# A change to a kernel

A Trainium2 kernel in raw Bass. Each change is traced through the code before it is run; then its result is given, and at the end why.

## The inputs

From the reference program:

~~~python
D_MODEL = 1024
BATCH = 1
SEQ = 256
DEPTH = 2
GRID_W = 64
CHUNK = 128
EPS = 1e-6
MIX_WIDTH = D_MODEL
RET_HEADS = 8
RET_DH = (MIX_WIDTH // 2) // RET_HEADS
RET_WIDTH = RET_HEADS * RET_DH
ROPE_BASE = 10000.0
NA_HEADS = 8
NA_DH = (MIX_WIDTH // 2) // NA_HEADS
NA_WIDTH = NA_HEADS * NA_DH
NA_WIN_R = 8
NA_WIN_C = 16
NA_QBLK = 16
AB_IN_DIM = 4 * RET_WIDTH + 3 * NA_WIDTH
SSD_INNER = 2 * D_MODEL
SSD_HEADDIM = 64
SSD_HEADS = SSD_INNER // SSD_HEADDIM
SSD_GROUPS = 4
SSD_HPG = SSD_HEADS // SSD_GROUPS
SSD_STATE = 128
SSD_CONV = 5
SSD_XBC = SSD_INNER + 2 * SSD_GROUPS * SSD_STATE
SSD_IN_DIM = SSD_INNER + SSD_XBC + 2 * SSD_HEADS
FFN_DIM = 2816
FFN_CONV = 3
N_EVEN = (DEPTH + 1) // 2
N_ODD = DEPTH // 2
DEPTH_2 = 1
HEAD_DIM = 64
MOBA_HEADS = 8
NSA_HEADS = 8
NSA_GROUPS = 2
NSA_HPG = NSA_HEADS // NSA_GROUPS
N_HEADS_TOTAL = MOBA_HEADS + NSA_HEADS
MOBA_WIDTH = MOBA_HEADS * HEAD_DIM
NSA_WIDTH = NSA_HEADS * HEAD_DIM
NSA_KV_WIDTH = NSA_GROUPS * HEAD_DIM
def setup_inputs(seed=0):
    out = dict(first_inputs(seed))
    for name, value in second_inputs(seed + 1).items():
        if name != "x":
            out[name + "_2"] = value
    return out
def setup_inputs(seed=0):
    import zlib
    import numpy as np
    out = dict(_drawn_inputs(seed))
    spreads = {}
    factors = {'c_conv_b': 3.436,
     'norm_w_2': 5.67,
     'q_norm_a_2': 8.0,
     'k_norm_a_2': 8.0,
     'q_norm_b_2': 8.0,
     'k_norm_cmp_2': 8.0,
     'k_norm_sel_2': 8.0,
     'k_norm_win_2': 8.0,
     'cmp_pos_k_2': 8.0,
     'cmp_w1_k_2': 4.325,
     'cmp_w2_k_2': 4.534,
     'cmp_pos_v_2': 8.0,
     'rel_bias_2': 3.754}
    for name, (base, spread) in spreads.items():
        noise = np.random.default_rng([zlib.crc32(name.encode()), seed]).standard_normal(out[name].shape)
        drawn = base * np.exp(spread * noise) if base else spread * noise
        out[name] = jnp.asarray(drawn.astype(out[name].dtype))
    for name, factor in factors.items():
        out[name] = (out[name] * factor).astype(out[name].dtype)
    return out
~~~

## The kernel

This version passes the check below. Parts that the changes do not touch are left out, as marked.

~~~python
from contextlib import ExitStack
import numpy as np
import concourse.bass as bass
from concourse import mybir
ALU = mybir.AluOpType
ACT = mybir.ActivationFunctionType
F32 = mybir.dt.float32
F32R = mybir.dt.float32r
AXX = mybir.AxisListType.X
P = 128
S = 256
NT = S // P
D = 1024
KD = D // P
# ... lines 15 to 27 left out
NRAW, NHI, NLO = 4, 3, 3
# ... lines 29 to 38 left out
    def done(self, family, key=0, by=1):
        s = self.sem(family)
        self.count[family] += by
        assert (family, key) not in self.marks or by == 16, (family, key)
        self.marks[(family, key)] = self.count[family]
        return s, by
    def at(self, family, key=0):
        s = self.sem(family)
        if self.known is None:
            return s, max(1, self.marks.get((family, key), 1))
        return s, self.known[(family, key)]
# ... lines 50 to 54 left out
def shape_constants():
    i = np.arange(P)
    ident = np.eye(P)
# ... lines 58 to 70 left out
    nm = np.where((kc[None] >= c0) & (kc[None] < c0 + 16), 0.0, NEG)
# ... lines 72 to 79 left out
    at, n = {}, 0
    for name, a in parts:
        at[name] = (n, n + a.shape[1])
# ... lines 83 to 112 left out
def build(nc, I, out, known):
    ctx = ExitStack()
    with ctx:
        C = Counts(nc, ctx, known)
        done, at = C.done, C.at
        def sb(name, shape, dt=F32):
            return ctx.enter_context(nc.sbuf_tensor(name, shape, dt))
        PS = ctx.enter_context(nc.psum_tensor("PS", [P, 8, 512], F32))
        x = sb("x", [P, NT, D])
        hn = sb("hn", [P, NT, D])
        Th = sb("Th", [P, 16, S], F32R)
        Tl = sb("Tl", [P, 16, S], F32R)
# ... lines 125 to 151 left out
        ident = cc("ident")
        def col(name, j=0):
            c = col_at[name] + j
            return cols[:, c:c + 1]
        slots, slot_no = [], {}
# ... lines 157 to 224 left out
        for a, nm in enumerate(("GA", "GB")):
            for n in range(2):
                tm((nm, n), w2, GM + D * a + 512 * n)
        for nm, w in (("YA", I["w_branch_a_2"][0]), ("YB", I["w_branch_b_2"][0])):
# ... lines 229 to 236 left out
        hi_of = lambda n: whi[split_no[n] % NHI]
        lo_of = lambda n: wlo[split_no[n] % NLO]
        def split_at(n, step):
            return split[min(split_no[n] + step, len(split) - 1)]
        def view(a, *shape):
            n = int(np.prod(shape))
            v = A[:, a:a + n]
            if len(shape) == 2:
                v = v.rearrange("p (a b) -> p a b", a=shape[0])
            elif len(shape) == 3:
                v = v.rearrange("p (a b c) -> p a b c", a=shape[0], b=shape[1])
            return v
        rqk = [view(1024 * i, NT, 512) for i in range(2)]
        nabias = view(0, NH, 6 * GW)
        rv, rg, nv = (view(3072 + 1024 * i, NT, 512) for i in range(3))
# ... lines 252 to 300 left out
        kcT = view(13952, 32)
        w2c = view(13984, 2, 2, DH)
        gb = view(14240, NT, 24)
        gbr = gpost[0:24, 512:768]
        cpr = view(14288, NT, P)
        cpt = view(14544, NT, P)
# ... lines 307 to 312 stand in the diff
        negs = A[0:16, 7552:7936]
        relb = A[0:32, 7936:7952]
        t5r = A[0:16, 13600:13984]
        chain = {}
        def link(eng, name, ins):
# ... lines 318 to 324 stand in the diff
            return at("w_lo_v" if n in by_vector else "w_lo", n)
        def xbc_bank(g, j):
            return (3, 2, 2 if g else 1)[j]
        sums_before, kept_before = {}, {}
        for g in range(SG):
            b = slot_no[(("bc", g + 1), 0)] if g + 1 < SG else slot_no[("mo1", 0)]
# ... lines 331 to 335 left out
        def norm_bank(l):
            return 0 if l in (2, 4) else 4
# ... lines 338 to 346 left out
        def _(sp):
# ... lines 348 to 377 left out
            for n, (parts, width) in enumerate(slots):
# ... lines 379 to 386 left out
                if n == slot_no[("nv", 0)]:
                    sp.wait_ge(*at("na_rows"))
                    sp.wait_ge(*at("turned", ("rk", 3)))
# ... lines 390 to 397 left out
                if n >= NRAW:
                    sp.wait_ge(*(at("w_used", n - NRAW) if n - NRAW in whole else low(n - NRAW)))
                    if n == NRAW:
                        sp.wait_ge(*low_half(0))
# ... lines 402 to 412 left out
        def _(pool):
# ... lines 414 to 419 left out
            for n, (parts, width) in enumerate(slots):
# ... lines 421 to 427 left out
                if n >= NLO:
                    pool.wait_ge(*at("w_used", split_at(n, -NLO)))
                step = min(512, width // 2)
                for c in range(0 if n else width // 2, width, step):
# ... lines 432 to 434 left out
                    i = nc.gpsimd.tensor_tensor(lo_of(n)[:, c:e], raw[n % NRAW][:, c:e],
                                                hi_of(n)[:, c:e].bitcast(F32), ALU.subtract)
                    if n in halved and e == width // 2:
# ... lines 438 to 440 left out
        def _(pe):
            mm = nc.tensor.matmul
            def three(o, wh, wl, ah, al, first, last, moving_w):
                if moving_w:
                    mm(o, ah, wh, start=first, stop=False)
                    mm(o, ah, wl, start=False, stop=False)
                    return mm(o, al, wh, start=False, stop=last)
                mm(o, wh, ah, start=first, stop=False)
                mm(o, wh, al, start=False, stop=False)
                return mm(o, wl, ah, start=False, stop=last)
            def slot_tm(name, b0, kt0, first, last, ncol=512, nk=4, fresh=None, f0=None, mid=None, mid_at=None):
                n = slot_no[name]
                pe.wait_ge(*(low_half(n) if n in halved else low(n)))
                h, l = hi_of(n), lo_of(n)
                for k in range(nk):
                    if n in halved and k == nk // 2:
                        pe.wait_ge(*low(n))
                    if mid and k == (mid_at or nk // 2):
                        mid()
                    if fresh:
                        pe.wait_ge(*at("T_lo", (fresh, (kt0 % KD if f0 is None else f0) + k)))
                    for t in range(NT):
                        i = three(PS[:, b0 + t, 0:ncol], h[:, k * ncol:(k + 1) * ncol], l[:, k * ncol:(k + 1) * ncol],
                                  Th[:, kt0 + k, t * P:(t + 1) * P], Tl[:, kt0 + k, t * P:(t + 1) * P],
                                  first and k == 0, last and k == nk - 1, True)
                i.then_inc(*done("w_used", n))
            def block_tm(name, b0, fresh=None):
                slot_tm((name, 0), b0, 0, True, False, fresh=fresh)
                slot_tm((name, 1), b0, 4, False, True, fresh=fresh)
# ... lines 470 to 481 stand in the diff
                        i = three(PS[:, b, m * S:(m + 1) * S], h[:, c:c + P], l[:, c:c + P], Th[:, k, :], Tl[:, k, :],
                                  k == 0, k == KD - 1, False)
                if 1 in halves:
                    i.then_inc(*done("w_used", n))
            def slot_dn(name, ah, al, first, b0=4, mid=None, halves=(0, 1)):
                n = slot_no[name]
                if 0 in halves:
                    pe.wait_ge(*low(n))
                h, l = hi_of(n), lo_of(n)
                order = [(k, t, hf) for k in halves for t in range(NT) for hf in range(2)]
                for j, (k, t, hf) in enumerate(order):
                    if mid and j == 4:
                        mid()
                    c = k * D + hf * 512
                    i = three(PS[:, b0 + 2 * t + hf, :], h[:, c:c + 512], l[:, c:c + 512], ah(k, t), al(k, t),
                              first and k == 0, False, True)
                if 1 in halves:
                    i.then_inc(*done("w_used", n))
            def last_two(names, acts, ready, b0=4, mid=None, by_tile=None):
                ns = [slot_no[name] for name in names]
                for t in range(NT):
                    for s, n in enumerate(ns):
                        if t == 0:
                            pe.wait_ge(*low(n))
# ... lines 506 to 509 left out
                        h, l = hi_of(n), lo_of(n)
                        ah, al = acts[s]
                        for hf in range(2):
                            if mid and (t, s, hf) == (0, 0, 1):
                                mid()
                            for k in range(2):
                                c = k * D + hf * 512
                                i = three(PS[:, b0 + 2 * t + hf, :], h[:, c:c + 512], l[:, c:c + 512], ah(k, t), al(k, t),
# ... lines 518 to 520 left out
                        if t == NT - 1:
                            i.then_inc(*done("w_used", n))
            def tr(o, src, idn):
                return nc.tensor.transpose(o, src, idn)
            def to_T(name, src, nk, b0, k0=0):
                for k in range(k0, nk):
                    for t in range(NT):
                        i = tr(PS[:, b0 + k // 2, (k % 2) * S + t * P:(k % 2) * S + (t + 1) * P],
                               src[:, t, k * P:(k + 1) * P], ident)
                    i.then_inc(*done("turned", (name, k)))
            def warm(bank, n):
                for _ in range(n):
# ... lines 533 to 549 stand in the diff
                for k in range(KD):
                    if k % 4 == 0:
                        pe.wait_ge(*at("n_hn", (l, t, k // 4)))
                    i = tr(PS[:, norm_bank(l) + k // 2, (k % 2) * S + t * P:(k % 2) * S + (t + 1) * P],
                           hn[:, t, k * P:(k + 1) * P], ident)
                    if k % 2:
                        i.then_inc(*done("turned", (("n", l, t), k)))
            def first_block():
                tile_T(4, 0)
                for t in range(NT):
                    for hf in range(2):
                        n = slot_no[("qa", hf)]
                        if t == 0:
                            pe.wait_ge(*(low_half(n) if hf else low(n)))
                        h, w = hi_of(n), lo_of(n)
                        for k in range(4):
                            if (t, hf, k) == (0, 1, 2):
                                pe.wait_ge(*low(n))
                            if (t, hf, k) == (0, 1, 3):
                                tile_T(4, 1)
                            kk = 4 * hf + k
                            pe.wait_ge(*at("T_lo", (("n", 4, t), kk)))
                            i = three(PS[:, 4 + t, :], h[:, k * 512:(k + 1) * 512], w[:, k * 512:(k + 1) * 512],
# ... lines 573 to 578 stand in the diff
                for t in range(NT):
                    if t == 0:
                        pe.wait_ge(*low(nz))
                    h, w = hi_of(nz), lo_of(nz)
                    for k in range(4):
                        pe.wait_ge(*at("T_lo", (("n", 2, t), k)))
                        i = three(PS[:, 4 + t, :], h[:, k * 512:(k + 1) * 512], w[:, k * 512:(k + 1) * 512],
                                  Th[:, k, t * P:(t + 1) * P], Tl[:, k, t * P:(t + 1) * P], k == 0, False, True)
                    if t:
                        i.then_inc(*done("w_used", nz))
                    else:
                        pe.wait_ge(*low(nd))
                        pe.wait_ge(*at("x", (1, 1, 1)))
                    h, w = hi_of(nd), lo_of(nd)
                    for k in range(KD):
                        if (t, k) == (0, 6):
                            tile_T(2, 1)
                        pe.wait_ge(*at("T_lo", (("n", 2, t), k)))
                        i = three(PS[0:64, 6, t * P:(t + 1) * P], h[:, 64 * k:64 * k + 64], w[:, 64 * k:64 * k + 64],
                                  Th[:, k, t * P:(t + 1) * P], Tl[:, k, t * P:(t + 1) * P], k == 0, k == KD - 1, False)
                i.then_inc(*done("w_used", nd))
            def out_slot(name, j, kt, fresh, mid=None, halves=(0, 1)):
                pe.wait_ge(*at("T_lo", fresh))
                slot_dn((name, j), lambda k, t: Th[:, kt + k, t * P:(t + 1) * P],
                        lambda k, t: Tl[:, kt + k, t * P:(t + 1) * P], j == 0, 0, mid, halves)
            def out_last(name, n, kts, fresh=(), mid=None, by_tile=None):
                tiles = lambda T, kt: lambda k, t: T[:, kt + k, t * P:(t + 1) * P]
                last_two([(name, n - 2), (name, n - 1)], [(tiles(Th, kt), tiles(Tl, kt)) for kt in kts],
                         [("T_lo", f) for f in fresh], 0, mid, by_tile)
            def ffn(l):
                for i in range(FI + 1):
# ... lines 610 to 619 stand in the diff
                            pe.wait_ge(*at("f_alo", (l, j)))
                            slot_dn(("D", l, j), tiles(aTh, j % 2), tiles(aTl, j % 2), j == 0)
                pair = (FI - 2, FI - 1)
                last_two([("D", l, j) for j in pair], [(tiles(aTh, j % 2), tiles(aTl, j % 2)) for j in pair],
                         [("f_alo", (l, j)) for j in pair])
            pe.wait_ge(*at("load_ident"))
            pe.wait_ge(*at("load_mix0"))
            tr(PS[:, 0, 0:8], rowm, ident[0:8, 0:8]).then_inc(*done("mix0_T"))
            norm_T(0)
            pe.wait_ge(*at("mix0_col"))
            block_tm("rq", 0, ("n", 0))
            block_tm("rk", 2)
            pe.wait_ge(*at("lg"))
            pe.wait_ge(*at("load_rows"))
            for r in range(NR):
                i = tr(PS[:, 4 + r // 4, (r % 4) * P:(r % 4 + 1) * P], rowb[:, r, :], ident)
            i = tr(PS[:, 6, 0:8], rowb[0:8, NR, :], ident[0:8, 0:8])
# ... lines 637 to 639 left out
            pe.wait_ge(*read(("rq", 1)))
            block_tm("rv", 0)
            pe.wait_ge(*at("cols_act"))
            pe.wait_ge(*at("cols"))
            for a, nm in enumerate(("rq", "rk")):
                pe.wait_ge(*at("rope", (nm, 1)))
                to_T(nm, rqk[a], 4, 4 + 2 * a)
            pe.wait_ge(*read(("rk", 1)))
            slot_fm(("nq", 0), 2)
            pe.wait_ge(*at("rT", ("rq", 1)))
            pe.wait_ge(*at("rT", ("rk", 1)))
# ... lines 651 to 659 left out
            def ret_out(h):
                pe.wait_ge(*at("r_m", h))
                if h == 0:
                    pe.wait_ge(*read(("rv", 1)))
                for t in range(NT):
                    for s in range(NT):
                        a = (1 - s) * S + t * P
                        i = mm(PS[:, 6 + t, h * DH:(h + 1) * DH], msc[h % 2][:, a:a + P],
                               rv[:, s, h * DH:(h + 1) * DH], start=s == 0, stop=s == NT - 1)
                i.then_inc(*done("r_pv", h))
            for p in range(NH // 2):
                ret_scores(p)
                if p < 2:
                    slot_fm(("nq", 1), 3, halves=(p,))
                else:
                    if p == 2:
                        pe.wait_ge(*read(("rv", 1)))
                    slot_fm(("nk", 0), 0, halves=(p - 2,))
                ret_out(2 * p)
                ret_out(2 * p + 1)
            slot_fm(("nk", 1), 1)
            pe.wait_ge(*read(("nq", 1)))
            block_tm("rg", 2)
            def pairs(tag, heads, causal, hook):
                n = len(heads) // 2
                def turn(i):
# ... lines 686 to 688 left out
                    for t in range(NT):
                        for c in range(t + 1 if causal else NT):
                            o = tr(PS[:, 6, (2 * t + c) * P:(2 * t + c + 1) * P], sc[i % 2][:, t, c * P:(c + 1) * P], ident)
# ... lines 692 to 729 left out
            def na_value(hf):
                if hf == 0:
                    pe.wait_ge(*read(("nk", 1)))
                slot_tm(("nv", hf), 0, 4 * hf, hf == 0, hf == 1, mid=turn_ret if hf else None, mid_at=2)
# ... lines 734 to 736 left out
            def mo_first():
                pe.wait_ge(*read(("nv", 1)))
                pe.wait_ge(*at("T_lo", ("y0a", 3)))
# ... lines 740 to 744 left out
            pe.wait_ge(*read(("nk", 1)))
            pe.wait_ge(*at("gn_c", 1))
            pairs("na", [operands(h, nqT, nkT, h // 2, lambda c, h=h: nv[:, c, h * DH:(h + 1) * DH]) for h in range(NH)], False,
                  keyed({(0, "a"): (lambda: na_value(0),), (0, "b"): (lambda: na_value(1),), (1, "a"): (mo_first,),
                         (2, "a"): (lambda: out_slot("mo0", 1, 10, ("y0a", 3), halves=(0,)),),
# ... lines 750 to 756 stand in the diff
                if g == SG:
                    ssd_out(j, mid)
                elif j == 0:
                    if g >= 1:
                        pe.wait_ge(*at("c_cnv", (g - 1, 1)))
                    slot_fm((("bc", g), 0), xbc_bank(g, 2), mid=mid)
                elif j == 1:
                    if g >= 1:
                        pe.wait_ge(*at("c_cnv", (g - 1, 0)))
                    slot_fm((("xs", g), 0), 3, mid=mid)
                elif j == 2:
                    if g >= 1:
                        pe.wait_ge(*at("c_cnv", (g, 2)))
                    slot_fm((("xs", g), 1), 2, mid=mid)
                elif j == 3:
                    if g >= 2:
                        pe.wait_ge(*read((("z", g - 1), 1)))
                    slot_tm((("z", g), 0), 0, 0, True, False, mid=mid, mid_at=3)
                else:
                    slot_tm((("z", g), 1), 0, 4, False, True, mid=mid)
            def ssd_out(j, mid=None):
# ... lines 778 to 781 left out
                out_slot("mo1", j, (8 + 2 * j) % 16, (("y", j // 2), 2 * (j % 2) + 1), mid)
# ... lines 783 to 785 left out
            def last_turn(c):
                pe.wait_ge(*at("s_yl", c))
                for k in range(4):
                    i = tr(PS[:, 7 - c, k * P:(k + 1) * P], hn[:, c, 512 + k * P:512 + (k + 1) * P], ident)
                i.then_inc(*done("turned", ("yl", c)))
            def ssd(g):
                last = g == SG - 1
                def turned_x():
                    pe.wait_ge(*at("cv", (g, 1)))
                    pe.wait_ge(*(at("s_m", (g - 1, 3)) if g else read((("z", 0), 1))))
                    for t in range(NT):
                        for j in range(4):
                            i = tr(PS[:, 4 + t, j * P:(j + 1) * P], cvb[:, j, t * P:(t + 1) * P], ident)
# ... lines 799 to 807 left out
                for c in range(NT):
                    tr(PS[:, 6, c * P:(c + 1) * P], bct[g % 2][:, 0, c * P:(c + 1) * P], ident)
# ... lines 810 to 826 left out
                ssd_slot(g + 1, 2, mid=(lambda: ssd_turn(g - 1)) if g else None)
# ... lines 828 to 835 left out
                def tile_diag(c):
                    if g and not c:
                        pe.wait_ge(*at("T_lo", (("y", g - 1), 3)))
# ... lines 839 to 844 left out
                if last:
                    ssd_slot(g + 1, 5, mid=lambda: last_turn(0))
# ... lines 847 to 859 left out
            for t in range(NT):
                i = tr(PS[:, 7, S + 64 * t:S + 64 * t + 64], dtr[:, t * P:(t + 1) * P], ident[0:64, 0:64])
            i.then_inc(*done("dt_T"))
            ssd_slot(0, 1)
            ssd_slot(0, 2)
            slot_tm((("z", 0), 1), 4, 4, False, True, mid=run_sums)
# ... lines 866 to 872 stand in the diff
            def head_T(nm, a, b0):
                pe.wait_ge(*read((nm, 1)))
                to_T(nm, hn[:, :, 512 * (a % 2):512 * (a % 2) + 512], 4, b0)
            pe.wait_ge(*read(("qa", 1)))
            block_tm("va", 0)
            head_T("qa", 0, 4)
# ... lines 879 to 884 left out
            pe.wait_ge(*low(n))
            for k in range(KD):
                i = three(PS[0:24, 0, 0:S], hi_of(n)[:, 24 * k:24 * k + 24], lo_of(n)[:, 24 * k:24 * k + 24],
                          Th[:, k, :], Tl[:, k, :], k == 0, k == KD - 1, False)
            i.then_inc(*done("w_used", n))
            pe.wait_ge(*at("hT", (0, 1)))
            pe.wait_ge(*at("hT", (1, 1)))
            def gates_T():
                pe.wait_ge(*at("gb_row"))
                for t in range(NT):
                    i = tr(PS[:, 0, 256 + 24 * t:256 + 24 * t + 24], gbr[:, t * P:(t + 1) * P], ident[0:24, 0:24])
                i.then_inc(*done("gb_T"))
            def cmp_hidden(a, j):
# ... lines 898 to 907 left out
                i.then_inc(*done("w_used", n))
# ... lines 909 to 925 left out
            def cmp_keys_T():
                pe.wait_ge(*at("c_kn"))
                tr(PS[:, 1, 0:32], kcm[0:32, 0, :], ident[0:32, 0:32]).then_inc(*done("c_kt"))
# ... lines 929 to 938 left out
            def cmp_turn():
                pe.wait_ge(*at("c_p"))
                for t in range(NT):
                    i = tr(PS[:, 0, t * P:(t + 1) * P], cpr[:, t, :], ident)
# ... lines 943 to 959 left out
            def branch_a(n):
                pe.wait_ge(*(read((("GB", 1), 1)) if n else at("T_lo", ("y2a", 3))))
# ... lines 962 to 973 left out
            G = lambda nm, n, hf: lambda: gate(nm, n, hf)
# ... lines 975 to 1000 left out
        def _(act):
            nxt = [0]
            def high(upto):
                while nxt[0] <= min(upto, NS - 1):
                    n = nxt[0]
                    if n in whole:
                        nxt[0] += 1
                        continue
                    parts, width = slots[n]
                    act.wait_ge(*at(f"w_raw{n % NRAW}", n))
                    if n >= NHI:
                        act.wait_ge(*at("w_used", split_at(n, -NHI)))
                    hf = width // 2
                    act.activation(hi_of(n)[:, 0:hf], raw[n % NRAW][:, 0:hf], ACT.Copy).then_inc(*done("w_hi_half", n))
                    act.activation(hi_of(n)[:, hf:width], raw[n % NRAW][:, hf:width], ACT.Copy).then_inc(*done("w_hi", n))
                    nxt[0] += 1
            def high_part(n, hf):
                assert nxt[0] == n or hf == 0
                nxt[0] = n
                half = slots[n][1] // 2
                if hf == 0:
                    act.wait_ge(*at(f"w_raw{n % NRAW}", n))
                    act.wait_ge(*at("w_used", split_at(n, -NHI)))
                act.activation(hi_of(n)[:, hf * half:(hf + 1) * half], raw[n % NRAW][:, hf * half:(hf + 1) * half], ACT.Copy)\
                    .then_inc(*done(("w_hi_half", "w_hi")[hf], n))
                nxt[0] += hf
            def used(name, ahead=True):
                n = slot_no[name]
                high(split_at(n, 2))
                act.wait_ge(*at("w_used", n))
                if ahead:
                    high(split_at(n, 3))
            def sqrt_of(key, o, i, width):
                act.activation(o, i, ACT.Sqrt, scale=1.0 / width, bias=eps[0:o.shape[0], 0:1]).then_inc(*done("root", key))
            def T_hi(name, nk, kt0, b0, gains, k0=0):
                for k in range(k0, nk):
                    if k % 2 == 0:
                        act.wait_ge(*at("turned", (name, k + 1)))
                    src = PS[:, b0 + k // 2, (k % 2) * S:(k % 2 + 1) * S]
                    g = gains(k)
                    act.activation(Th[:, kt0 + k, :], src, ACT.Identity, scale=1.0 if g is None else g)\
                        .then_inc(*done("T_hi", (name, k)))
            def norm(l, gain):
                act.wait_ge(*at("eps"))
                act.activation(st[:, 157:158], eps[:, 0:1], ACT.Sqrt)
                for t in range(NT):
# ... lines 1047 to 1050 left out
                    if t == 1:
                        high(0)
                act.wait_ge(*at("mix0_T"))
                act.activation(cols[:, col_at["mix0"]:col_at["mix0"] + 8], PS[:, 0, 0:8], ACT.Copy)\
                    .then_inc(*done("mix0_col"))
                act.wait_ge(*at("mix0_col"))
                T_hi(("n", l), KD, 0, norm_bank(l), lambda k: col(gain, k))
            def post_norm(l, last, gain, b0=4):
                n = slot_no[last]
                def squares(t, hf):
                    act.wait_ge(*(at("w_used", n) if (t, hf) == (1, 1) else at("sum", (n, t, hf))))
# ... lines 1062 to 1071 left out
                def normed(t):
                    for hf in range(2):
                        act.wait_ge(*at("x", (l, t, hf)))
                        c = 16 + 2 * t + hf
                        act.activation(hn[:, t, 512 * hf:512 * hf + 512], x[:, t, 512 * hf:512 * hf + 512], ACT.Square, scale=RD,
                                       accum_out=st[:, c:c + 1]).then_inc(*done("n_ss", (l + 1, t, hf)))
                    act.wait_ge(*at("n_eps", (l + 1, t)))
                    act.wait_ge(*at("n_ss", (l + 1, t, 1)))
                    act.activation(st[:, 2 + t:3 + t], st[:, 17 + 2 * t:18 + 2 * t], ACT.Sqrt, bias=st[:, 20 + t:21 + t])\
                        .then_inc(*done("root", ("n", l + 1, t)))
                def tile_hi(t, k0=0, k1=KD):
                    for k in range(k0, k1):
                        if k % 2 == 0:
                            act.wait_ge(*at("turned", (("n", l + 1, t), k + 1)))
                        a = (k % 2) * S + t * P
                        act.activation(Th[:, k, t * P:(t + 1) * P], PS[:, norm_bank(l + 1) + k // 2, a:a + P], ACT.Identity,
                                       scale=col(gain, k)).then_inc(*done("T_hi", (("n", l + 1, t), k)))
                act.activation(st[:, 157:158], eps[:, 0:1], ACT.Sqrt)
                high(n + 1)
                squares(0, 0)
                squares(0, 1)
                root_post(0)
                normed(0)
                if l + 1 == 2:
                    high(n + 2)
                if l + 1 == 4:
# ... lines 1098 to 1117 stand in the diff
            def t5_rows(j):
                act.wait_ge(*at("t5_src"))
                act.dma_start(toe[32 * j:32 * j + 32, :], bc(t5s, 0, 32)).then_inc(*done("t5_out", 0, 16))
            def ffn(l):
                for i in range(FI + 1):
                    if l == 0 and 1 <= i <= 4:
# ... lines 1124 to 1130 stand in the diff
                            j = (0, 1, 22, 23)[q] + 2 * i
                            act.activation(fac[i % 2][:, q, :],
                                           PS[:, 2 * (i % 2) + q // 2, (q % 2) * S:(q % 2 + 1) * S], ACT.Identity,
                                           scale=col(f"fw{l}1", j), bias=col(f"fb{l}", j)).then_inc(*done("f_ctr", (l, i, q)))
                        act.wait_ge(*at("f_cg", (l, i)))
                        act.activation(fac[i % 2][:, 0:2, :], fac[i % 2][:, 0:2, :], ACT.Gelu_apprx_tanh)\
                            .then_inc(*done("f_gelu", (l, i)))
                        if i >= 2:
                            act.wait_ge(*at("w_used", slot_no[("D", l, i - 2)]))
                        act.wait_ge(*at("f_prod", (l, i)))
                        act.activation(aTh[:, i % 2, :, :], fpr[i % 2][:, :, :], ACT.Copy).then_inc(*done("f_ahi", (l, i)))
                        high(slot_no[("V", l, i)] + 3)
            act.dma_start(cst[:, 0:P], I["const_table"][:, 0:P]).then_inc(*done("load_ident", 0, 16))
            act.dma_start(rowm, I["norm_mix_pre"][0].rearrange("(k p) -> k p", p=P)).then_inc(*done("load_mix0", 0, 16))
            def set_up():
                act.wait_ge(*at("set_up"))
                for b in range((NR + 3) // 4):
                    n = min(4, NR - 4 * b) * P
                    i = act.activation(cols[:, 512 * b:512 * b + n], PS[:, 4 + b, 0:n], ACT.Copy)
# ... lines 1150 to 1161 left out
            high(3)
            high(slot_no[("rk", 0)] + 1)
            softplus("ret", True, 16)
            def copy_block(nm, dst, b0, scale=1.0, func=ACT.Copy):
# ... lines 1166 to 1168 left out
            def copy_fm(nm, j, dst, b0, scale=1.0):
                act.wait_ge(*at("w_used", slot_no[(nm, j)]))
                act.activation(dst[:, 2 * j:2 * j + 2, :], PS[:, b0 + j, :].rearrange("p (a b) -> p a b", a=2),
                               ACT.Copy, scale=scale).then_inc(*done("read_a", (nm, j)))
            used(("rk", 1))
            high(slot_no[("rv", 0)] + 2)
# ... lines 1175 to 1180 left out
            used(("rv", 1))
            copy_block("rv", rv, 0)
            for a, nm in enumerate(("rq", "rk")):
                for j in range(2):
                    act.wait_ge(*at("turned", (nm, 2 * j + 1)))
                    act.activation((rqT, rkT)[a][:, 2 * j:2 * j + 2, :],
                                   PS[:, 4 + 2 * a + j, :].rearrange("p (a b) -> p a b", a=2),
                                   ACT.Copy, scale=(1.0, DH ** -0.5)[a]).then_inc(*done("rT", (nm, j)))
# ... lines 1189 to 1192 left out
            def after_slot(name):
                high(split_at(slot_no[name], 3))
# ... lines 1195 to 1208 left out
            act.wait_ge(*at("w_used", slot_no[("rg", 1)]))
# ... lines 1210 to 1245 left out
            def value_copy():
                act.wait_ge(*at("w_used", slot_no[("nv", 1)]))
# ... lines 1248 to 1260 left out
            def ssd_centre(g, j, ahead=True):
                used(((("xs", g), j) if j < 2 else (("bc", g), 0)), ahead)
                for m in range(2):
                    ch = 4 * g + 2 * j + m if j < 2 else 16 + 4 * m + g
                    act.activation(cvb[:, 2 * j + m, :], PS[:, xbc_bank(g, j), m * S:(m + 1) * S], ACT.Identity,
                                   scale=col("cw2", ch), bias=col("cb", ch)).then_inc(*done("c_ctr", (g, 2 * j + m)))
# ... lines 1267 to 1271 left out
            def ssd(g):
# ... lines 1273 to 1287 left out
                if g:
                    act.wait_ge(*at("w_used", slot_no[(("z", g), 1)]))
# ... lines 1290 to 1334 left out
            def last_hi(c):
# ... lines 1336 to 1339 left out
                i.then_inc(*done("T_hi", ("yl", c)))
# ... lines 1341 to 1348 left out
            act.activation(dtr, PS[0:64, 6, 0:S], ACT.Copy).then_inc(*done("dt_row"))
# ... lines 1350 to 1360 left out
            act.activation(csum, PS[0:32, 7, :], ACT.Copy).then_inc(*done("csum"))
# ... lines 1362 to 1364 left out
            act.wait_ge(*at("w_used", slot_no[(("z", 0), 1)]))
# ... lines 1366 to 1380 left out
            def head_squares(nm, b0):
                act.wait_ge(*at("w_used", slot_no[(nm, 1)]))
                for t in range(NT):
                    if t == 0 and nm != "qa":
                        act.wait_ge(*at("q_ss", {"ka": "qa", "qb": "ka", "ksv": "qb"}[nm]))
                    act.activation(sqb[:, t, :], PS[:, b0 + t, :], ACT.Square).then_inc(*done("q_sq", (nm, t)))
                if nm == "ksv":
                    for t in range(NT):
                        v = PS[:, b0 + t, :].rearrange("p (w c d) -> p w c d", w=2, c=2)[:, :, 1, :]
                        act.activation(vsw[:, t, :, :], v, ACT.Copy).then_inc(*done("vsw", t))
# ... lines 1391 to 1412 left out
            def cmp_part(a):
                act.wait_ge(*at("w_used", slot_no[("w1" + "kv"[a], 1)]))
                act.activation(part[:, a, :], PS[:, 1 - a, 0:256], ACT.Copy).then_inc(*done("c_part", a))
# ... lines 1416 to 1425 left out
            def block_done(nm, dst, scale=1.0, func=ACT.Silu):
                act.wait_ge(*at("w_used", slot_no[(nm, 1)]))
# ... lines 1428 to 1440 left out
            def cmp_turned():
                act.wait_ge(*at("c_pt"))
                act.activation(cpt[:, :, :], PS[:, 0, 0:S].rearrange("p (a b) -> p a b", a=2), ACT.Copy).then_inc(*done("c_pte"))
# ... lines 1444 to 1450 left out
            pairs("att", 12, True, keyed({
                (0, "b"): (lambda: head_T("qb", 2, qbT, (qn + 7, qn + 7), 2),),
                (1, "b"): (lambda: head_squares("ksv", 2),),
                (2, "x"): (lambda: head_root("ksv"), lambda: high_part(slot_no[("za", 0)], 0)),
                (2, "a"): (lambda: next_tb(0), lambda: high_part(slot_no[("za", 0)], 1)),
                (2, "m"): (lambda: cmp_part(0),),
                (2, "b"): (lambda: head_T("ksv", 3, kswT, (qn + 3, qn + 4), 2), lambda: cmp_part(1), lambda: high(slot_no[("za", 1)])),
                (3, "a"): (lambda: next_tb(4), lambda: high(slot_no[("zb", 0)])), (3, "m"): (lambda: cmp_gelu(0), U(("za", 0))),
# ... lines 1459 to 1463 left out
                (8, "b"): (lambda: T_hi("y2a", 4, 8, 0, lambda k: None),),
                (9, "m"): (U((("GB", 1), 0)),), (10, "m"): (lambda: gates("GB", 1), U((("GB", 1), 1))),
                (11, "b"): (U((("YA", 0), 0)),)}))
            T_hi("y2b", 4, 12, 4, lambda k: None)
            after_slot((("YA", 1), 0))
            after_slot((("YB", 0), 0))
            T_hi("mrg0", 4, 0, 6, lambda k: None)
            after_slot((("YB", 1), 0))
            T_hi("mrg1", 4, 4, 4, lambda k: None)
            used(("fo", 3))
        @block.vector
        def _(dve):
            tt, ts, stt3 = nc.vector.tensor_tensor, nc.vector.tensor_scalar, nc.vector.scalar_tensor_tensor
            lk = lambda ins: link(dve, "dve", ins)
            def T_lo(name, nk, kt0, b0, gains, k0=0):
                for k in range(k0, nk):
                    if k % 2 == 0:
                        dve.wait_ge(*at("T_hi", (name, k + 1)))
                    src = PS[:, b0 + k // 2, (k % 2) * S:(k % 2 + 1) * S]
                    g = gains(k)
                    stt3(out=Tl[:, kt0 + k, :], in0=src, scalar=1.0 if g is None else g,
                         in1=Th[:, kt0 + k, :].bitcast(F32), op0=ALU.mult, op1=ALU.subtract)\
                        .then_inc(*done("T_lo", (name, k)))
            def weights_low(n):
                dve.wait_ge(*at("w_hi", n))
                if n >= NLO:
                    dve.wait_ge(*at("w_used", split_at(n, -NLO)))
                tt(lo_of(n)[:, :], raw[n % NRAW][:, :], hi_of(n)[:, :].bitcast(F32), ALU.subtract)\
                    .then_inc(*done("w_lo_v", n))
            def norm(l, gain):
                for t in range(NT):
                    dve.wait_ge(*at("root", ("n", l, t)))
                    lk(nc.vector.reciprocal(st[:, t:t + 1], st[:, 2 + t:3 + t]))
                    ts(hn[:, t, :], x[:, t, :], st[:, t:t + 1], None, ALU.mult).then_inc(*done("n_hn", (l, t)))
                dve.wait_ge(*at("w_hi_half", 0))
                h = slots[0][1] // 2
                tt(wlo[0][:, 0:h], raw[0][:, 0:h], whi[0][:, 0:h].bitcast(F32), ALU.subtract).then_inc(*done("w_lo_v", 0))
                T_lo(("n", l), KD, 0, norm_bank(l), lambda k: col(gain, k))
            def post_norm(l, gain, b0=4):
# ... lines 1503 to 1514 stand in the diff
                    for hf in range(2):
# ... lines 1516 to 1522 stand in the diff
                        if k % 2 == 0:
                            dve.wait_ge(*at("T_hi", (("n", l + 1, t), k + 1)))
                        a = (k % 2) * S + t * P
                        stt3(out=Tl[:, k, t * P:(t + 1) * P], in0=PS[:, norm_bank(l + 1) + k // 2, a:a + P], scalar=col(gain, k),
                             in1=Th[:, k, t * P:(t + 1) * P].bitcast(F32), op0=ALU.mult, op1=ALU.subtract)\
                            .then_inc(*done("T_lo", (("n", l + 1, t), k)))
                def normed(t):
                    dve.wait_ge(*at("n_ss", (l + 1, t, 0)))
                    ts(st[:, 20 + t:21 + t], st[:, 16 + 2 * t:17 + 2 * t], EPS, None, ALU.add).then_inc(*done("n_eps", (l + 1, t)))
                    dve.wait_ge(*at("root", ("n", l + 1, t)))
                    lk(nc.vector.reciprocal(st[:, t:t + 1], st[:, 2 + t:3 + t]))
                    for hf in range(2):
                        ts(hn[:, t, 512 * hf:512 * hf + 512], x[:, t, 512 * hf:512 * hf + 512], st[:, t:t + 1], None, ALU.mult)\
                            .then_inc(*done("n_hn", (l + 1, t, hf)))
                dve.wait_ge(*at("load_gpost", l))
# ... lines 1538 to 1547 stand in the diff
                return stt3(out=dst[:, a:a + n], in0=src[:, b:b + n], scalar=ws, in1=dst[:, a:a + n], op0=ALU.mult, op1=ALU.add)
            def ffn(l):
                for i in range(FI):
                    p = i % 2
                    bank = lambda q: PS[:, 2 * p + q // 2, (q % 2) * S:(q % 2 + 1) * S]
                    j = lambda q: (0, 1, 22, 23)[q] + 2 * i
                    for hv in range(2):
                        dve.wait_ge(*at("f_ctr", (l, i, 2 * hv + 1)))
                        for q in (2 * hv, 2 * hv + 1):
                            o = taps(fac[p][:, q, :], bank(q), col(f"fw{l}0", j(q)), -1)
                        lk(o)
                        for q in (2 * hv, 2 * hv + 1):
                            o = taps(fac[p][:, q, :], bank(q), col(f"fw{l}2", j(q)), 1)
# ... lines 1561 to 1567 left out
                    if i >= 2:
                        dve.wait_ge(*at("w_used", slot_no[("D", l, i - 2)]))
# ... lines 1570 to 1572 left out
                    elif i == FI - 2:
# ... lines 1574 to 1600 left out
            def rope(nm, a, b0):
                dve.wait_ge(*at("w_used", slot_no[(nm, 1)]))
# ... lines 1603 to 1615 left out
            rope("rq", 0, 0)
# ... lines 1617 to 1762 left out
            def last_lo(c):
                dve.wait_ge(*at("T_hi", ("yl", c)))
# ... lines 1765 to 1767 left out
                i.then_inc(*done("T_lo", ("yl", c)))
# ... lines 1769 to 1850 left out
            def head_scale(nm, a, b0):
                dve.wait_ge(*at("root", ("q", nm)))
                lk(nc.vector.reciprocal(st[:, 136:152], st[:, 120:136]))
                if a >= 2:
                    dve.wait_ge(*at("turned", (("qa", "ka")[a - 2], 3)))
# ... lines 1856 to 1880 left out
            def cmp_windows():
                dve.wait_ge(*at("w_used", slot_no[("kv", 0)]))
# ... lines 1883 to 1937 left out
            def branch_a(n):
                dve.wait_ge(*at("w_used", slot_no[(("YA", n), 0)]))
# ... lines 1940 to 1982 left out
            for n in range(2):
                dve.wait_ge(*at("w_used", slot_no[(("YB", n), 0)]))
# ... lines 1985 to 1994 left out
            for t in range(NT):
                for hf in range(2):
                    n = slot_no[("fo", 3)]
                    dve.wait_ge(*(at("w_used", n) if (t, hf) == (1, 1) else at("sum", (n, t, hf))))
# ... lines 1999 to 2025 left out
~~~

## The check

Each version is built for the chip and then run in the instruction-level simulator with its race detector on. The run must end, and the outputs must be finite and agree with the reference within bounds. A version can fail by a data race, a semaphore race, a deadlock, NaN or inf, wrong values, a read of memory that it has not written, or a refusal by the build. The simulator fills memory that was never written with NaN and refuses most reads of bytes that still belong to an earlier tile.

## Change 1, to the kernel above

~~~diff
--- before.py
+++ after.py
@@ -307,6 +307,7 @@
         sg = {("GA", 0): view(0, NT, 512), ("GB", 0): view(1024, NT, 512), ("GA", 1): view(3072, NT, 512), ("GB", 1): sqb}
         fac = [view(1024 * i, 4, S) for i in range(2)]
         fpr = [view(2048 + 512 * i, 2, S) for i in range(2)]
+        fg0 = view(4096, NT, S)
         rowb = view(6144, NR + 1, P)
         rowm = A[0:8, 7040:7168]
         oneh = A[0:32, 7168:7552]
@@ -318,7 +319,7 @@
             chain[name] = chain.get(name, 0) + 1
             ins.then_inc(*done(name + "_chain", chain[name]))
             eng.wait_ge(*at(name + "_chain", chain[name]))
-        halved = {slot_no[(nm, hf)] for nm in ("rq", "rk", "rv") for hf in range(2)} | {slot_no[("qa", 1)]}
+        halved = {slot_no[(nm, hf)] for nm in ("rq", "rk", "rv") for hf in range(2)} | {slot_no[("qa", 1)], slot_no[("V", 0, 0)], slot_no[("V", 1, 0)]}
         def low_half(n):
             return at("w_lo_half", n) if n else at("w_lo_v", 0)
         def low(n):
@@ -470,12 +471,14 @@
             def slot_fm(name, b, fresh=None, mid=None, halves=(0, 1)):
                 n = slot_no[name]
                 if 0 in halves:
-                    pe.wait_ge(*low(n))
+                    pe.wait_ge(*(low_half(n) if n in halved else low(n)))
                 h, l = hi_of(n), lo_of(n)
                 for m in halves:
                     if mid and m == 1:
                         mid()
                     for k in range(KD):
+                        if n in halved and m == 0 and k == KD // 2:
+                            pe.wait_ge(*low(n))
                         if fresh and m == 0:
                             pe.wait_ge(*at("T_lo", (fresh, k)))
                         c = k * 256 + m * P
@@ -533,17 +536,12 @@
                     mm(PS[:, bank, :], ident, cst[:, 0:512], start=True, stop=True)
             def norm_T(l):
                 for t in range(NT):
-                    if l == 0:
-                        pe.wait_ge(*at("n_hn", (l, t)))
+                    pe.wait_ge(*at("n_hn", (l, t)))
                     for k in range(KD):
-                        if l and k % 4 == 0:
-                            pe.wait_ge(*at("n_hn", (l, t, k // 4)))
                         i = tr(PS[:, norm_bank(l) + k // 2, (k % 2) * S + t * P:(k % 2) * S + (t + 1) * P],
                                hn[:, t, k * P:(k + 1) * P], ident)
                         if t == NT - 1:
                             i.then_inc(*done("turned", (("n", l), k)))
-                    if l and t == 0:
-                        warm(4 - norm_bank(l), 3)
             def tile_T(l, t):
                 if t:
                     pe.wait_ge(*at("T_lo", (("n", l, 0), KD - 1)))
@@ -573,6 +571,27 @@
                                       Th[:, kk, t * P:(t + 1) * P], Tl[:, kk, t * P:(t + 1) * P], kk == 0, kk == 7, True)
                         if t:
                             i.then_inc(*done("w_used", n))
+            def first_gate(l):
+                r = 2 * l + 1
+                n = slot_no[("G", l, 0)]
+                tile_T(r, 0)
+                warm(0, 1)
+                pe.wait_ge(*low(n))
+                h, w = hi_of(n), lo_of(n)
+                for t in range(NT):
+                    for k in range(KD):
+                        if (t, k) == (0, 4):
+                            tile_T(r, 1)
+                        pe.wait_ge(*at("T_lo", (("n", r, t), k)))
+                        i = three(PS[:, 2, t * S:(t + 1) * S], h[:, k * S:(k + 1) * S], w[:, k * S:(k + 1) * S],
+                                  Th[:, k, t * P:(t + 1) * P], Tl[:, k, t * P:(t + 1) * P], k == 0, k == KD - 1, True)
+                    i.then_inc(*(done("w_used", n) if t else done("f_g0", l)))
+            def gate_T(l):
+                for m in range(2):
+                    for t in range(NT):
+                        pe.wait_ge(*at("f_g0c", (l, t)))
+                        i = tr(PS[:, 0, m * S + t * P:m * S + (t + 1) * P], fg0[:, t, m * P:(m + 1) * P], ident)
+                i.then_inc(*done("f_g0T", l))
             def first_ssd():
                 tile_T(2, 0)
                 nz, nd = slot_no[(("z", 0), 0)], slot_no[("dt", 0)]
@@ -610,10 +629,13 @@
                     if i < FI:
                         if i >= 2:
                             pe.wait_ge(*at("f_conv", (l, i - 2)))
-                        slot_fm(("G", l, i), 2 * (i % 2), ("n", 2 * l + 1) if i == 0 else None)
+                        if i == 1:
+                            pe.wait_ge(*at("f_g0c", (l, 1)))
                         if i == 0:
-                            pe.wait_ge(*at("T_lo", (("n", 2 * l + 1), KD - 1)))
-                        slot_fm(("V", l, i), 2 * (i % 2) + 1)
+                            first_gate(l)
+                        else:
+                            slot_fm(("G", l, i), 2 * (i % 2))
+                        slot_fm(("V", l, i), 2 * (i % 2) + 1, mid=(lambda: gate_T(l)) if i == 0 else None)
                     tiles = lambda T, p: lambda k, t: T[:, p, k, t * P:(t + 1) * P]
                     for j in ffn_down(i):
                         if j < FI - 2:
@@ -750,7 +772,6 @@
                          (3, "a"): (lambda: out_slot("mo0", 1, 10, ("y0a", 3), halves=(1,)),),
                          (3, "b"): (lambda: turn_na(0),)}))
             out_last("mo0", 4, (12, 14), [("y0b", 1), ("y0b", 3)], mid=lambda: turn_na(2))
-            norm_T(1)
             ffn(0)
             first_ssd()
             def ssd_slot(g, j, mid=None):
@@ -866,7 +887,6 @@
             for g in range(SG):
                 ssd(g)
             out_last("mo1", 8, (4, 6), by_tile=[("T_lo", ("yl", 0)), ("T_lo", ("yl", 1))])
-            norm_T(3)
             ffn(1)
             first_block()
             block_tm("ka", 2)
@@ -1098,20 +1118,14 @@
                     high_part(n + 2, 0)
                 squares(1, 0)
                 squares(1, 1)
-                if l + 1 in (2, 4):
-                    tile_hi(0, 0, 4)
+                tile_hi(0, 0, 4)
                 root_post(1)
-                if l + 1 in (2, 4):
-                    tile_hi(0, 4)
-                    if l + 1 == 4:
-                        high_part(n + 2, 1)
-                    normed(1)
-                    high(n + 3)
-                    tile_hi(1)
-                    return
+                tile_hi(0, 4)
+                if l + 1 == 4:
+                    high_part(n + 2, 1)
                 normed(1)
-                high(n + 2)
-                T_hi(("n", l + 1), KD, 0, norm_bank(l + 1), lambda k: col(gain, k))
+                high(n + 2 if l + 1 in (1, 3) else n + 3)
+                tile_hi(1)
             def load_gpost(l):
                 src = (I["norm_mix_post"], I["norm_ffn_post"])[l % 2][l // 2:l // 2 + 1, :]
                 act.dma_start(gpost[:, :], src.to_broadcast([P, D])).then_inc(*done("load_gpost", l, 16))
@@ -1124,7 +1138,13 @@
                         t5_rows(i - 1)
                     if i < FI:
                         for q in range(4):
-                            if q % 2 == 0:
+                            if (i, q) == (0, 0):
+                                for t in range(NT):
+                                    act.wait_ge(*(at("w_used", slot_no[("G", l, 0)]) if t else at("f_g0", l)))
+                                    act.activation(fg0[:, t, :], PS[:, 2, t * S:(t + 1) * S], ACT.Copy).then_inc(*done("f_g0c", (l, t)))
+                                high(split_at(slot_no[("G", l, 0)], 3))
+                                act.wait_ge(*at("f_g0T", l))
+                            elif q % 2 == 0:
                                 used(("GV"[q // 2], l, i))
                             if q == 0 and i >= 2:
                                 act.wait_ge(*at("f_prod", (l, i - 2)))
@@ -1503,12 +1523,11 @@
                 def product(t, hf):
                     dve.wait_ge(*at("p_ss", (l, t, hf)))
                     return tt(hn[:, t, 512 * hf:512 * hf + 512], PS[:, b0 + 2 * t + hf, :], gpost[:, 512 * hf:512 * hf + 512], ALU.mult)
-                tiles = l + 1 in (2, 4)
                 def post(t):
                     product(t, 0)
                     ts(st[:, 8 + t:9 + t], st[:, 4 + 2 * t:5 + 2 * t], EPS, None, ALU.add).then_inc(*done("p_eps", (l, t)))
                     lk(product(t, 1))
-                    if tiles and t:
+                    if t:
                         tile_lo(0, 0, 4)
                     dve.wait_ge(*at("root", ("p", l, t)))
                     lk(nc.vector.reciprocal(st[:, 14 + t:15 + t], st[:, 10 + t:11 + t]))
@@ -1516,7 +1535,7 @@
                         xv = x[:, t, 512 * hf:512 * hf + 512]
                         stt3(out=xv, in0=hn[:, t, 512 * hf:512 * hf + 512], scalar=st[:, 14 + t:15 + t], in1=xv,
                              op0=ALU.mult, op1=ALU.add).then_inc(*done("x", (l, t, hf)))
-                    if tiles and t:
+                    if t:
                         tile_lo(0, 4)
                 def tile_lo(t, k0=0, k1=KD):
                     for k in range(k0, k1):
@@ -1538,10 +1557,7 @@
                 for t in range(NT):
                     post(t)
                     normed(t)
-                if tiles:
-                    tile_lo(1)
-                else:
-                    T_lo(("n", l + 1), KD, 0, norm_bank(l + 1), lambda k: col(gain, k))
+                tile_lo(1)
             def taps(dst, src, ws, shift):
                 n = S - abs(shift)
                 a, b = (-shift, 0) if shift < 0 else (0, shift)
~~~

### Trace

1. The hunks in order.
   - `fg0 = view(4096, NT, S)`: a new SBUF view, columns 4096 to 4607 of `A`.
   - `halved` gains slots `("V",0,0)` and `("V",1,0)`. This touches families `w_lo_half`, `w_lo`.
   - `slot_fm` waits for the low half first, then for `low(n)` at m=0, k=4.
   - `norm_T` loses its branches for l>0 and its `warm`.
   - `first_gate` and `gate_T` are new. They use banks 4 to 7, 0 and 2, and semaphores `f_g0`, `f_g0c`, `f_g0T`, `w_used`.
   - The PE `ffn` calls `first_gate` at i=0, waits `f_g0c` at i=1 and passes `gate_T` as `mid` of V.
   - `norm_T(1)` and `norm_T(3)` are removed.
   - ACT `post_norm` always goes tile by tile, and `high` goes to n+2 or n+3.
   - ACT `ffn` copies gate 0 from bank 2 into `fg0`, then waits `f_g0T`.
   - DVE `post` and `post_norm` always use `tile_lo`.

2. View `fg0`. It is neither `fac` (0 to 2047) nor `fpr` (2048 to 3071), and it ends before `rowb` at 6144. It overlaps `rg` (view at 4096), which belongs to the mixer. The other views that might lie there are in omitted lines. ACT writes both tiles before `gate_T` reads them: `f_g0c` is incremented by each copy, and PE waits `at("f_g0c", (l, t))` ahead of each transpose. Uninitialised data is ruled out here.

3. Half weights for V. The width is KD*256 = 2048, so the half is 1024 columns. At m=0, k=0..3 the largest column is 3*256+127 = 895, inside the half. At k=4 `pe.wait_ge(*low(n))` runs. On Pool the step is min(512, 1024) = 512, so e takes 512, 1024, 1536 and 2048, and `e == width // 2` is met once. Whether these slots are in `by_vector` is in omitted lines. The printed code closes the rest.

4. Does the tile order of `post_norm` still move, or can PE, ACT and DVE lock? For l=0:
   - DVE runs `post(0)`, `normed(0)`, which increments `n_hn` of (1,0,0) and (1,0,1). PE `tile_T(1,0)` turns tile 0 into banks 4 to 7.
   - ACT then runs `tile_hi(0,0,4)`, which needs only `turned` of tile 0. DVE `tile_lo(0,0,4)` needs those `T_hi`.
   - `p_eps` for t=1 is issued before that `tile_lo`, so ACT `root_post(1)` can go on. `tile_hi(0,4)`, the `x` writes and `tile_lo(0,4)` follow, then `normed(1)`.
   - PE at (t,k)=(0,4) calls `tile_T(1,1)`. It waits `T_lo` of tile 0, k=7, which comes before `normed(1)` on DVE, and then `n_hn` of tile 1.
   
   No cycle appears.

5. Weights for that stretch. With n the last mixer slot, `high(n + 1)` covers G and `high(n + 2)` covers V before `tile_hi(1)`. Splitting G+3 needs an earlier slot used, and ACT calls it only after `w_used` of G. PE `gate_T` runs between the halves of V, after ACT has been given `f_g0` and `w_used`. ACT's wait on `f_g0T` is therefore met, because V needs nothing from ACT beyond the splits already issued. No deadlock shows.

6. Banks shared with the end of the mixer. `out_last` uses b0=0, so the sums are in banks 0 to 3: bank 0 is (t=0,hf=0), bank 1 is (0,1), bank 2 is (1,0), bank 3 is (1,1).
   - `warm(0,1)` writes bank 0 after `tile_T(1,0)` has waited for `n_hn` of tile 0. On DVE that comes after both products of tile 0, which themselves waited `p_ss` from ACT. Bank 0 is free.
   - The gate's first matmul into bank 2 waits `T_lo` of tile 0, k=0. That `tile_lo` comes after `lk(product(1, 1))`, hence after `product(1, 0)`, which waited for ACT's `p_ss`. Bank 2 is free.

7. Gate products. `three(..., True)` streams the weights: the stationary is `Th[:, k, t*P:(t+1)*P]`, 128 tokens, and the moving operand is 256 columns. The output `PS[:, 2, t*S:(t+1)*S]` is [128, 256], so t=0 occupies fp32 columns 0 to 255 of bank 2 and t=1 columns 256 to 511. The t=1 `start` clears the bits of the whole bank, but the t=0 group is already closed, so its values remain. `gate_T` puts channel block m at columns m*256 + t*128 of bank 0, the layout that `slot_fm` gives.

8. Is the read of bank 2 ordered against the second tile's writes? On PE the increment is `i.then_inc(*(done("w_used", n) if t else done("f_g0", l)))`, so after 24 matmuls of t=0 it raises `f_g0`. PE then enters t=1 at once. Its only waits are `T_lo` of (("n",1,1), k). It issues 24 more matmuls into columns 256 to 511 of the same bank 2.
   
   On ACT the t=0 trip waits only `at("f_g0", l)` and runs `act.activation(fg0[:, 0, :], PS[:, 2, 0:256], ACT.Copy)`. Only the t=1 trip waits `w_used`. PE does not wait for `f_g0c` of (0,0) before t=1; its first waits on `f_g0c` stand in `gate_T`, after the whole loop.
   
   So nothing orders ACT's read of bank 2, partitions 0 to 127, with PE's writes to bank 2, partitions 0 to 127.

9. Could disjoint columns excuse it? The Trainium skill's PSUM page says that a TensorE write and a ScalarE read in one bank and quadrant at once raise a collision, disjoint columns included, and that guards must go by bank and quadrant. The neighbouring code keeps to it: `T_hi` waits `turned` of k+1 before reading the even half of a bank, and `first_block` gives each tile its own bank, `PS[:, 4 + t, :]`.

10. Could timing part them through `T_lo`? For t=1 those values come from DVE after ACT's `tile_hi(1)`, and ACT reaches its `f_g0` wait after the same `tile_hi(1)`. `T_lo` depends on nothing ACT does after `f_g0`. The copy may start as t=1 starts, and both streams are live together. `ffn(1)` repeats the pattern.

11. Other places: at i=1 PE waits `f_g0c` (l,1) before writing bank 2 again, and ACT reads bank 0 only after `f_g0T`. Both are closed.

12. Weighing: deadlock, wrong layout and stale data are closed by printed lines. The open item is bank 2 in `first_gate(0)`, with PE's t=1 matmuls against ACT's t=0 copy, unordered on every schedule. A race detector that works by bank is expected to stop there first, in the first `ffn`.

Verdict before the run: it fails with a data race (chance of passing: 8 in 100).

### Result

The version failed with a data race.

~~~text
PsumBankConflict: PSUM bank conflict (core 0): Activation READ(PS) and the earlier PE WRITE(PS) both use PSUM bank 2, partitions 0-31, and nothing orders them: the earlier instruction is PE instruction #772 and engine Activation is only synchronized with PE instructions through #754.
Prior Instruction I-2378 :  PE Matmult out=[dt.float32@PS_set+1280:[[4096, 128], [1, 256]]] in=[dt.float32r@whi0_set+1280:[[2048, 128], [1, 256]], dt.float32r@Tl_set+1408:[[4096, 128], [1, 128]]] start_tensor_calc=False stop_tensor_calc=False tile_size=(128, 128) tile_position=(0, 0) 
Current Instruction I-8082 : ACT Activation wait:S[f_g0]>=1 out=[dt.float32@arena_set+4096:[[14800, 128], [1, 256]]] in=[dt.float32@PS_set+1024:[[4096, 128], [1, 256]], 0, 1, 0] func=ActivationFunctionType.Copy  update:S[f_g0c]++1
~~~

## Trying a fix

Step 8 found it: the earlier instruction's output `PS_set+1280` is bank 2, column 256, and `Tl_set+1408` is k=5, t=1. Activation, synchronized through PE #754 only, reads `PS_set+1024` after `f_g0`; #772 is unordered. Each token tile gets its own bank; bank 3 preserves the overlap.

~~~diff
--- before.py
+++ after.py
@@ -584,5 +584,5 @@
                             tile_T(r, 1)
                         pe.wait_ge(*at("T_lo", (("n", r, t), k)))
-                        i = three(PS[:, 2, t * S:(t + 1) * S], h[:, k * S:(k + 1) * S], w[:, k * S:(k + 1) * S],
+                        i = three(PS[:, 2 + t, 0:S], h[:, k * S:(k + 1) * S], w[:, k * S:(k + 1) * S],
                                   Th[:, k, t * P:(t + 1) * P], Tl[:, k, t * P:(t + 1) * P], k == 0, k == KD - 1, True)
                     i.then_inc(*(done("w_used", n) if t else done("f_g0", l)))
@@ -1142,5 +1142,5 @@
                                 for t in range(NT):
                                     act.wait_ge(*(at("w_used", slot_no[("G", l, 0)]) if t else at("f_g0", l)))
-                                    act.activation(fg0[:, t, :], PS[:, 2, t * S:(t + 1) * S], ACT.Copy).then_inc(*done("f_g0c", (l, t)))
+                                    act.activation(fg0[:, t, :], PS[:, 2 + t, 0:S], ACT.Copy).then_inc(*done("f_g0c", (l, t)))
                                 high(split_at(slot_no[("G", l, 0)], 3))
                                 act.wait_ge(*at("f_g0T", l))
~~~

The t=0 copy now reads bank 2 while t=1 fills bank 3, and the t=1 copy waits for `w_used`. Bank 3's mixer sum is consumed by `product(1, 1)` before any `T_lo` of tile 1, and PE waits for `f_g0c` (l,1) before V of i=1 reuses the bank. No semaphore count changes. What remains is likely confined to left-out lines: another user of `fg0`'s columns, or the handling of the halved V slots. Chance of passing: 82 in 100.

The patched version passed the check.

The run confirms that the fault is cured: the two token tiles use different banks, the patched version passed, and it was not run on a chip. No wait was added, so ACT's first copy may still overlap PE's second tile, and nothing of the change is given up. `ffn(1)` goes through the same two lines. The forecast left the `fg0` columns and the halved V slots to left-out lines; the pass found no failure there. That bank 3 holds the sum which `product(1, 1)` reads also rests on a left-out line, the `b0` that `post_norm` is given for the mixer; no failure showed there either.

## Why change 1 failed

The rule that decides the case is in the Trainium skill's PSUM page: two engines must be kept apart, or ordered, by bank and quadrant, disjoint columns included. Before the change `slot_fm` produced gate 0, and ACT's `used` waited for `w_used` of the whole slot before it read the bank.

A chip would be harmed when the two overlap: by that page the collision raises an error and the colliding read mostly returns wrong data.

The trace in hindsight. Step 8 decided it, with step 9 supplying the per-bank rule. Step 2 is false in "ACT writes both tiles before `gate_T` reads them": the first transpose waits only for `f_g0c` of (l,0), so tile 1 may still be uncopied; each tile is still written before its own read. Steps 2 and 3 lean on omitted lines (other views, `by_vector`), step 5 on the slot order and step 6 on the b0 that `post_norm` is given for the mixer. Step 3 says too much in "The printed code closes the rest": the lines under `if n in halved and e == width // 2` are left out too. Step 12 therefore says too much in "closed by printed lines": deadlock and stale data were left partly to lines that are not shown. The pass of the patched version settles, in the simulator, that the `fg0` view, the half-slot waits and the `f_g0T` wait do not fail there.

To carry over. When a change lets one engine access part of a PSUM result while another engine, here TensorE, is still at work on another part, check that the two parts lie in different banks or in different 32-partition quadrants, or that a wait orders the accesses; different columns of one bank and quadrant do not separate them.
